# A change to a kernel

A Trainium2 kernel in Tile for eight cores. Each change is traced through the code before it is run; then its result is given, and at the end why.

## The inputs

From the reference program:

~~~python
D_MODEL = 2048
BATCH = 1
SEQ = 256
DEPTH = 2
N_EVEN = (DEPTH + 1) // 2
N_ODD = DEPTH // 2
EPS = 1e-6
D_FF = 4 * D_MODEL
GROUP_DIM = 128
D_A = D_MODEL // 2
D_B = D_MODEL - D_A
N_A_GROUPS = D_A // GROUP_DIM
CHUNK = 128
CONV_WIDTH = 31
D_AB_IN = 2 * D_A + 2 * D_B
N_HEADS = 16
Q_RANK = 512
KV_RANK = 512
NOPE_DIM = 128
ROPE_DIM = 64
V_DIM = 128
QK_DIM = NOPE_DIM + ROPE_DIM
D_MLA_IN = Q_RANK + KV_RANK + ROPE_DIM
ROPE_THETA = 10000.0
Q_BLOCK = 128
ATTN_SCALE = QK_DIM ** -0.5
kernel_name = "hybrid_sgu_conv_mla_adaln_trunk"
_drawn_inputs = setup_float32
def setup_float32(seed: int = 0) -> dict:
    key = jax.random.key(0)
    ks = jax.random.split(key, 32)
    f = jnp.float32
    nrm = lambda k, shp, sc: jax.random.normal(k, shp, f) * sc
    d = D_MODEL
    return {
        "x": nrm(ks[0], (BATCH, SEQ, d), 1.0),
        "c": nrm(ks[1], (BATCH, d), 1.0),
        "norm1_g": 1.0 + nrm(ks[2], (DEPTH, d), 0.02),
        "norm2_g": 1.0 + nrm(ks[3], (DEPTH, d), 0.02),
        "ada_w": nrm(ks[4], (DEPTH, d, 6 * d), 0.5 * d ** -0.5),
        "ada_b": nrm(ks[5], (DEPTH, 6 * d), 0.01),
        "mlp_w1": nrm(ks[6], (DEPTH, d, D_FF), d ** -0.5),
        "mlp_w2": nrm(ks[7], (DEPTH, D_FF, d), D_FF ** -0.5),
        "ab_w_in": nrm(ks[8], (N_EVEN, d, D_AB_IN), d ** -0.5),
        "sgu_norm_g": 1.0 + nrm(ks[9], (N_EVEN, N_A_GROUPS, GROUP_DIM), 0.02),
        "sgu_w": nrm(ks[10], (N_EVEN, N_A_GROUPS, CHUNK, CHUNK), CHUNK ** -0.5),
        "sgu_b": 1.0 + nrm(ks[11], (N_EVEN, N_A_GROUPS, CHUNK), 0.02),
        "conv_w": nrm(ks[12], (N_EVEN, CONV_WIDTH, D_B), CONV_WIDTH ** -0.5),
        "conv_b": nrm(ks[13], (N_EVEN, D_B), 0.01),
        "conv_ln_g": 1.0 + nrm(ks[14], (N_EVEN, D_B), 0.02),
        "conv_ln_b": nrm(ks[15], (N_EVEN, D_B), 0.01),
        "ab_w_out": nrm(ks[16], (N_EVEN, D_A + D_B, d), (D_A + D_B) ** -0.5),
        "mla_w_in": nrm(ks[17], (N_ODD, d, D_MLA_IN), d ** -0.5),
        "mla_q_norm_g": 1.0 + nrm(ks[18], (N_ODD, Q_RANK), 0.02),
        "mla_kv_norm_g": 1.0 + nrm(ks[19], (N_ODD, KV_RANK), 0.02),
        "mla_w_uq": nrm(ks[20], (N_ODD, Q_RANK, N_HEADS * QK_DIM), Q_RANK ** -0.5),
        "mla_w_ukv": nrm(ks[21], (N_ODD, KV_RANK, N_HEADS * (NOPE_DIM + V_DIM)), KV_RANK ** -0.5),
        "mla_q_head_g": 1.0 + nrm(ks[22], (N_ODD, QK_DIM), 0.02),
        "mla_k_head_g": 1.0 + nrm(ks[23], (N_ODD, QK_DIM), 0.02),
        "mla_w_out": nrm(ks[24], (N_ODD, N_HEADS * V_DIM, d), (N_HEADS * V_DIM) ** -0.5),
    }
def setup_float32(seed=0):
    import zlib
    import numpy as np
    out = dict(_drawn_inputs(seed))
    spreads = {}
    factors = {'norm1_g': 8.0,
     'norm2_g': 4.595,
     'sgu_norm_g': 24.179,
     'sgu_b': 8.0,
     'conv_b': 64.0,
     'conv_ln_g': 64.0,
     'conv_ln_b': 64.0,
     'mla_q_norm_g': 30.126,
     'mla_kv_norm_g': 34.966,
     'mla_q_head_g': 31.25,
     'mla_k_head_g': 27.158}
    for name, (base, spread) in spreads.items():
        noise = np.random.default_rng([zlib.crc32(name.encode()), seed]).standard_normal(out[name].shape)
        drawn = base * np.exp(spread * noise) if base else spread * noise
        out[name] = __import__('jax').numpy.asarray(drawn.astype(out[name].dtype))
    for name, factor in factors.items():
        out[name] = (out[name] * factor).astype(out[name].dtype)
    return out
def setup_inputs():
    return {k: jnp.asarray(v).astype(jnp.bfloat16) for k, v in setup_float32(0).items()}
~~~

## The kernel

This version passes the check below. Parts that the changes do not touch are left out, as marked.

~~~python
import numpy as np
import concourse.bass as bass
from concourse import mybir
T = ("core_a", "core_b", "hbm")
G = [list(range(8))]
F32 = mybir.dt.float32
F16 = mybir.dt.float16
BF = mybir.dt.bfloat16
FR = mybir.dt.float32r
AF = mybir.ActivationFunctionType
OP = mybir.AluOpType
AX = mybir.AxisListType
EPS = 1e-6
XS = 1.0 / 16.0
SCALE = 192 ** -0.5
ORDER = """
tab p p p a05 vec a11 g0 r0 r0 p p p p a10 sh1 p p g1 f0 f0 f0 f0 f0 w r1 r1 i0 f1 f1 i0 f1 f1 f1 w i0 i0 wr late w
b0 b0 b0 b0 i1 b0 w i1 b0 w i1 i1 a12 w b0 a14 w b0 b0 b0 b0 b0 b0 b1 b1 b1 b1 a13 sh2 w n0 n0 n0 b1 b1
d0 m0 m0 m0 m0 b1 b1 m0 m0 b1 b1 b1 b1 b1 m0 m0 n1 m0 n1 m0 n1 m0 m0 d1 m0
x0 q0 q0 q0 q0 m1 m1 m1 m1 m1 m1 m1 m1 m1 a15 x1 q0 q0 gb q0 q0 q0 q1 z0 q1 z0 q1 z0 q1 z0 q1 q1 z1 q1 q1 z1 q1 z1 z1
"""
CUTS = [13,13,44,46,48,49,82,92,93,95,99,103,145,145,145,145,145]
def input_shard_spec():
    return {
        "x": (None, None, T),
        "norm1_g": (None, T),
        "norm2_g": (None, T),
        "mlp_w1": (None, None, T),
        "mlp_w2": (None, T, None),
        "sgu_norm_g": (None, T, None),
        "sgu_w": (None, T, None, None),
        "sgu_b": (None, T, None),
        "conv_w": (None, None, T),
        "conv_b": (None, T),
        "conv_ln_g": (None, T),
        "conv_ln_b": (None, T),
        "mla_w_in": (None, T, None),
        "mla_w_uq": (None, None, T),
        "mla_w_ukv": (None, None, T),
        "mla_w_out": (None, T, None),
    }
def _rope_tables():
    inv = 10000.0 ** (-np.arange(0, 64, 2, dtype=np.float32) / np.float32(64))
    ang = np.arange(256, dtype=np.float32)[:, None] * inv.astype(np.float32)[None, :]
    co, si = np.cos(ang).astype(np.float32), np.sin(ang).astype(np.float32)
    return np.concatenate([co, co], 1), np.concatenate([-si, si], 1)
def kernel(tc, ins, outs):
    from contextlib import ExitStack
    with ExitStack() as es:
        _body(tc, ins, outs, es)
def _body(tc, ins, outs, es):
    nc = tc.nc
    ins = {k: v[tuple(slice(None) for _ in v.shape)] for k, v in ins.items()}
    out = outs[0]
    dve, act, pool, pe, sp = nc.vector, nc.scalar, nc.gpsimd, nc.tensor, nc.sync
    cpool = es.enter_context(tc.sbuf_pool(name="const", bufs=1))
    wp = es.enter_context(tc.sbuf_pool(name="wts", bufs=1))
    ap_ = es.enter_context(tc.sbuf_pool(name="acts", bufs=2))
    psp = es.enter_context(tc.psum_pool(name="psp", bufs=8))
    def acc(shape):
        return psp.tile(shape, F32, name="acc", tag="ps")
    def sm(shape, dt=F32):
        return psp.tile(shape, dt, name="sm", tag="ps")
    wdmas, plan, gates, cuts = [], [], [], list(CUTS)
    depth = {}
    def sync_on(d, other, why):
        tc.add_manual_dep(d.ins, other.ins.name,
                          mybir.DependencyInfo(mybir.DependencyClass.Sync, mybir.DependencyReason.DATA), reason=why)
    def wload(dst, src, q):
        d = sp.dma_start(out=dst, in_=src)
        if len(wdmas) >= q:
            sync_on(d, wdmas[-q], "bounded weight queue")
        while gates:
            sync_on(d, gates.pop(), "behind an exchange")
        wdmas.append(d)
    def emit(n):
        for _ in range(n):
            if plan:
                plan.pop(0)[1]()
    def need(key):
        while any(k == key for k, _ in plan):
            emit(1)
    def gate(ins_):
        gates.append(ins_)
        emit(cuts.pop(0) - len(wdmas))
    pid = sp.partition_id()
    pida = act.partition_id()
    cin = cpool.tile([128, 16], BF, name="cin")
    act.dma_start(out=cin[:], in_=ins["c"][0].rearrange("(p k) -> p k", k=16))
    xin = cpool.tile([128, 2, 256], BF, name="xin")
    act.dma_start(out=xin[:], in_=ins["x"][0].rearrange("(h t) f -> t h f", t=128))
    rowa = cpool.tile([32, 128], BF, name="rowa")
    act.dma_start(out=rowa[0:4, :], in_=ins["norm1_g"].rearrange("l (j p) -> (l j) p", p=128))
    act.dma_start(
        out=rowa[8:32, :],
        in_=ins["ada_b"].rearrange("l (c s) -> (l c) s", c=6)[:, bass.ds(pida * 256, 256)].rearrange(
            "a (j p) -> a j p", p=128))
    act.dma_start(out=rowa[4:8, :], in_=ins["norm2_g"].rearrange("l (j p) -> (l j) p", p=128))
    rowb = cpool.tile([35, 128], BF, name="rowb")
    rowc = cpool.tile([12, 128], BF, name="rowc")
    vc = cpool.tile([128, 13], F32, name="vc")
    sguw = cpool.tile([128, 128], BF, name="sguw")
    sgub = cpool.tile([128, 128], BF, name="sgub")
    co, si = _rope_tables()
    coT = nc.inline_tensor(np.ascontiguousarray(np.concatenate([co.T, co.T], 0)), name="rope_cos_t")
    siT = nc.inline_tensor(np.ascontiguousarray(np.concatenate([si.T, si.T], 0)), name="rope_sin_t")
    cos_t = cpool.tile([128, 256], F32, name="cos_t")
    sin_t = cpool.tile([128, 256], F32, name="sin_t")
    cos_f = cpool.tile([128, 2, 16], F32, name="cos_f")
    sin_f = cpool.tile([128, 2, 16], F32, name="sin_f")
    act.dma_start(out=cos_f[:], in_=coT[:, :].rearrange("p (h t) -> p h t", h=2)[:, :, bass.ds(pida * 16, 16)])
    act.dma_start(out=sin_f[:], in_=siT[:, :].rearrange("p (h t) -> p h t", h=2)[:, :, bass.ds(pida * 16, 16)])
    def small_loads_ab():
        pool.dma_start(out=rowb[0:31, :], in_=ins["conv_w"][0])
        pool.dma_start(out=rowb[31:32, :], in_=ins["sgu_norm_g"][0])
        pool.dma_start(out=rowb[32:33, :], in_=ins["conv_b"])
        pool.dma_start(out=rowb[33:34, :], in_=ins["conv_ln_g"])
        pool.dma_start(out=rowb[34:35, :], in_=ins["conv_ln_b"])
        pool.dma_start(out=sguw[:], in_=ins["sgu_w"][0, 0])
        pool.dma_start(out=sgub[:], in_=ins["sgu_b"][0].to_broadcast((128, 128)))
    def small_loads_mla():
        pool.dma_start(out=rowc[0:4, :], in_=ins["mla_q_norm_g"][0].rearrange("(m p) -> m p", p=128))
        pool.dma_start(out=rowc[4:8, :], in_=ins["mla_kv_norm_g"][0].rearrange("(m p) -> m p", p=128))
        pool.dma_start(out=rowc[8:9, 0:64], in_=ins["mla_k_head_g"][:, 128:192])
        pool.dma_start(out=rowc[8:9, 64:128], in_=ins["mla_k_head_g"][:, 128:192])
        pool.dma_start(out=rowc[9:10, :], in_=ins["mla_q_head_g"][:, 0:128])
        pool.dma_start(out=rowc[10:11, :], in_=ins["mla_k_head_g"][:, 0:128])
        pool.dma_start(out=rowc[11:12, 0:64], in_=ins["mla_q_head_g"][:, 128:192])
        pool.dma_start(out=rowc[11:12, 64:128], in_=ins["mla_q_head_g"][:, 128:192])
    tiles = {}
    def later(key, name, shape, tag, bufs, parts, q):
        n = parts(None)
        for i in range(n):
            def go(i=i):
                if i == 0:
                    tiles[key] = wp.tile(shape, BF, name=name, tag=tag, bufs=bufs)
                dst, src = parts(tiles[key], i)
                wload(dst, src, q)
            plan.append((key, go))
    def load_ada(l, c, q=3):
        src = ins["ada_w"][l].rearrange("(p k) f -> p k f", k=16)
        def parts(t, i=None):
            if t is None:
                return 4
            return t[:, 4 * i:4 * i + 4, :], src[:, 4 * i:4 * i + 4, bass.ds(pid * 256 + c * 2048, 256)]
        later(("ada", l, c), "ada", [128, 16, 256], "ada", 4, parts, q)
    diag2 = [wp.tile([128, 16, 128], BF, name="diag", tag="w2", bufs=8) for _ in range(2)]
    absrc = ins["ab_w_in"][0].rearrange("(k p) (c f) -> p k c f", p=128, c=4)
    def load_abin(c, k8):
        def parts(t, i=None):
            if t is None:
                return 4
            k, m = 4 * (i // 2), i % 2
            return (t[:, k:k + 4, m, :], absrc[:, 8 * k8 + k:8 * k8 + k + 4, 2 * c + m, bass.ds(pid * 128, 128)])
        later(("abin", c, k8), "abin", [128, 8, 2, 128], "abin", 4, parts, 4)
    def load_rows(key, name, tag, bufs, src, n, q=3):
        def parts(t, i=None):
            if t is None:
                return n
            w = 2048 // n
            return t[:, i * w:(i + 1) * w], src[:, i * w:(i + 1) * w]
        later(key, name, [128, 2048], tag, bufs, parts, q)
    def load_w1(l, ks=range(16)):
        src = ins["mlp_w1"][l].rearrange("(k p) f -> p k f", p=128)
        for k in ks:
            def parts(t, i=None, k=k):
                return 1 if t is None else (t[:], src[:, k, :])
            later(("w1", l, k), "w1", [128, 1024], "w1", 16, parts, 3)
    def load_w2(l, q):
        for k in range(8):
            load_rows(("w2", l, k), "w2", "w2", 8, ins["mlp_w2"][l][k * 128:(k + 1) * 128], 2, q)
    def load_one(key, name, shape, src):
        wsrc = list(src)
        def parts(t, i=None):
            return len(wsrc) if t is None else (wsrc[i][0](t), wsrc[i][1])
        later(key, name, shape, "abin", 4, parts, 3)
    def W(*key):
        need(key)
        return tiles[key]
    load_w1(0, [0])
    load_ada(0, 1, 4)
    load_ada(0, 0, 4)
    for c in (1, 0):
        for k8 in range(2):
            load_abin(c, k8)
    load_ada(0, 2, 4)
    for i in range(2):
        load_rows(("about", i), "about", "about", 2, ins["ab_w_out"][0][bass.ds(pid * 128 + i * 1024, 128), :], 2)
    load_ada(0, 4)
    load_ada(0, 3)
    load_w1(0, range(1, 16))
    load_w2(0, 4)
    load_ada(0, 5)
    load_ada(1, 1)
    load_ada(1, 0)
    wsrc = ins["mla_w_in"][0].rearrange("(j p) f -> p j f", p=128)
    for j in range(2):
# ... lines 198 to 203 left out
    for i in range(2):
        load_rows(("wmo", i), "wmo", "about", 2, ins["mla_w_out"][0][i * 128:(i + 1) * 128], 2)
    plan.append((("rope",), lambda: wload(cos_t[:], coT[:, :], 3)))
    plan.append((("rope",), lambda: wload(sin_t[:], siT[:, :], 3)))
    load_ada(1, 2)
    load_ada(1, 4)
    load_ada(1, 3)
    load_w1(1)
    load_w2(1, 3)
    load_ada(1, 5)
    emit(cuts.pop(0))
    wz = cpool.tile([128, 512], BF, name="wz")
    dve.memset(wz[:], 0.0)
    def warm(n):
        ps = acc([128, 512])
        for _ in range(n):
            pe.matmul(ps[:], lhsT=idb[:], rhs=wz[:], start=True, stop=True)
    id16 = cpool.tile([128, 128], F16, name="id16")
    idb = cpool.tile([128, 128], BF, name="idb")
    id32 = cpool.tile([128, 128], F32, name="id32")
    pool.memset(idb[:], 0.0)
    pool.affine_select(out=idb[:], in_=idb[:], compare_op=OP.not_equal, fill=1.0, base=0,
                       pattern=[[-1, 128]], channel_multiplier=1)
    pool.tensor_copy(out=id16[:], in_=idb[:])
    pool.tensor_copy(out=id32[:], in_=idb[:])
    ones32 = cpool.tile([128, 128], F32, name="ones32")
    dve.memset(ones32[:], 1.0)
    onesr = cpool.tile([128, 128], FR, name="onesr")
    dve.tensor_copy(out=onesr[:], in_=ones32[:])
    onesb = cpool.tile([128, 128], BF, name="onesb")
    dve.memset(onesb[:], 1.0)
    lnc = cpool.tile([128, 1], F32, name="lnc")
    dve.memset(lnc[:], 1.0 / 1024)
    o128 = cpool.tile([128, 128], BF, name="o128")
    dve.tensor_scalar(out=o128[:], in0=ones32[:], scalar1=1.0 / 128, scalar2=None, op0=OP.mult)
    o512 = cpool.tile([128, 128], BF, name="o512")
    dve.tensor_scalar(out=o512[:], in0=ones32[:], scalar1=1.0 / 512, scalar2=None, op0=OP.mult)
    ob64 = cpool.tile([128, 128], BF, name="ob64")
# ... lines 242 to 245 left out
    ln16 = cpool.tile([128, 1], F32, name="ln16")
    dve.memset(ln16[:], float(-np.log(XS)))
    mhalf = cpool.tile([128, 2], F32, name="mhalf")
    dve.memset(mhalf[:, 0:1], -0.5)
    dve.memset(mhalf[:, 1:2], EPS)
    epst = mhalf[:, 1:2]
    maskb = cpool.tile([128, 128], BF, name="maskb")
# ... lines 253 to 255 left out
    perm = cpool.tile([128, 128], FR, name="perm")
# ... lines 257 to 260 left out
    cth = cpool.tile([128, 16], F32, name="cth")
    act.activation(out=cth[:], in_=cin[:], func=AF.Tanh, scale=0.5)
    small_loads_ab()
    ch = cpool.tile([128, 16], F32, name="ch")
    dve.tensor_scalar(out=ch[:], in0=cin[:], scalar1=0.5, scalar2=None, op0=OP.mult)
    cact = cpool.tile([128, 16], F16, name="cact")
# ... lines 267 to 269 left out
    va = cpool.tile([128, 32], F32, name="va")
    dve.tensor_copy(out=va[:], in_=vps[:])
    xT = []
    for h in range(2):
# ... lines 274 to 276 left out
        t = cpool.tile([128, 2, 128], F32, name=f"xT{h}")
        dve.tensor_copy(out=t[:], in_=ps[:])
        xT.append(t)
    def diag(k):
        return diag2[k // 16][:, k % 16, :]
    wst = cpool.tile([128, 128], BF, name="wst")
    vb = cpool.tile([128, 35], F32, name="vb")
    lnh = cpool.tile([128, 2], F32, name="lnh")
    def ab_consts():
        vps2 = sm([128, 35], BF)
        pe.transpose(vps2[:], rowb[:], idb[0:35, 0:35])
        dve.tensor_copy(out=vb[:], in_=vps2[:])
        wps = sm([128, 128], BF)
        pe.transpose(wps[:], sguw[:], idb[:])
        return wps
    def ab_diag(wps):
        for k in range(31):
            if k % 2 == 0:
                act.activation(out=diag(k), in_=idb[:], func=AF.Copy, scale=vb[:, k:k + 1])
            else:
                dve.tensor_scalar(out=diag(k), in0=idb[:], scalar1=vb[:, k:k + 1], scalar2=None, op0=OP.mult)
        dve.tensor_copy(out=wst[:], in_=wps[:])
        pool.affine_select(out=wst[:], in_=wst[:], compare_op=OP.is_ge, fill=0.0, base=0,
                           pattern=[[1, 128]], channel_multiplier=-1)
        dve.tensor_scalar(out=lnh[:], in0=vb[:, 33:35], scalar1=0.5, scalar2=None, op0=OP.mult)
    ybuf = cpool.tile([128, 30 + 256], F16, name="ybuf")
    dve.memset(ybuf[:, 0:30], 0.0)
    mod = [cpool.tile([128, 12], F32, name=f"mod{l}") for l in range(2)]
    der = [cpool.tile([128, 12], F32, name=f"der{l}") for l in range(2)]
    shc = [cpool.tile([128, 4], F16, name=f"shc{l}") for l in range(2)]
    def ada(l, c):
        wt = W("ada", l, c)
        ps = sm([128, 2])
        for j in range(2):
            for k in range(16):
                pe.matmul(ps[:, j:j + 1], lhsT=wt[:, k, j * 128:(j + 1) * 128], rhs=cact[:, k:k + 1],
                          start=(k == 0), stop=(k == 15))
        o = 8 + l * 12 + c * 2
        m = mod[l][:, c * 2:c * 2 + 2]
        dve.tensor_tensor(out=m, in0=ps[:], in1=va[:, o:o + 2], op=OP.add)
        if c in (1, 4):
            g = (0 if c == 1 else 4) + l * 2
            d = der[l][:, c * 2:c * 2 + 2]
            dve.scalar_tensor_tensor(out=d, in0=m, scalar=1.0, in1=va[:, g:g + 2], op0=OP.add, op1=OP.mult)
            dve.tensor_scalar(out=d, in0=d, scalar1=XS, scalar2=None, op0=OP.mult)
        elif c in (0, 3):
            q = 0 if c == 0 else 2
            dve.tensor_copy(out=shc[l][:, q:q + 2], in_=m)
        elif c == 5:
            dve.tensor_scalar(out=der[l][:, 10:12], in0=m, scalar1=64.0, scalar2=None, op0=OP.mult)
    def gs(l, n):
        return der[l][:, 2:4] if n == 1 else der[l][:, 8:10]
    def shf(l, n):
        return shc[l][:, 0:2] if n == 1 else shc[l][:, 2:4]
    def allgather(h, dst, src, pat):
        with tc.collective(replica_groups=G, shared_outs=[dst], sems=1, stream=f"s{h}") as cc:
            inc = cc.remote_dma_broadcast_einops(dst.bitcast(mybir.dt.uint16), src.bitcast(mybir.dt.uint16), remote_sem=cc.sems[0], repeat=pat)
            cc.wait_inc(cc.sems[0], inc, acquire=[dst])
    def alltoall(h, dst, src, pat):
        with tc.collective(replica_groups=G, shared_outs=[dst], sems=1, stream=f"s{h}") as cc:
            inc = cc.remote_dma_broadcast_einops(dst.bitcast(mybir.dt.uint16), src.bitcast(mybir.dt.uint16), remote_sem=cc.sems[0], rearrange=pat)
            cc.wait_inc(cc.sems[0], inc, acquire=[dst])
    pay = []
    for h in range(2):
        t = cpool.tile([128, 262], F16, name=f"pay{h}")
        dve.memset(t[:], 0.0)
        pay.append(t)
    def squares(h):
        sq = ap_.tile([128, 2, 128], BF, name="sq", tag="t5", bufs=9)
        act.activation(out=sq[:], in_=xT[h][:], func=AF.Square)
        return sq
    def stats(h):
        sq = squares(h)
        ps = sm([128, 1])
        for j in range(2):
            pe.matmul(ps[:], lhsT=sq[:, j, :], rhs=onesb[:, 0:1], start=(j == 0), stop=(j == 1))
        act.copy(out=pay[h][:, 260:262].bitcast(F32), in_=ps[:])
    def payload_shift(l, n):
        dve.tensor_copy(out=pay[0][:, 0:260].rearrange("p (j c) -> p j c", c=130)[:, :, 128:129],
                        in_=shf(l, n).unsqueeze(2))
    last = [None]
    def payload(h, l, n):
        x = xT[h]
        p = pay[h]
        g = gs(l, n)
        for j in range(2):
            last[0] = dve.tensor_scalar(out=p[:, j * 130:j * 130 + 128], in0=x[:, j, :], scalar1=g[:, j:j + 1],
                                        scalar2=None, op0=OP.mult)
        return p
    def gather_h(h):
        gate(last[0])
        r = ap_.tile([128, 8, 262], F16, name="hg", tag="hg")
        allgather(h, r[:], pay[h][:], "R p f -> S p R f")
        return r
    def rstd_diag(r):
        st = ap_.tile([128, 4], F32, name="st", tag="st")
        dve.tensor_reduce(out=st[:, 0:1], in_=r[:, :, 260:262].bitcast(F32).rearrange("p r o -> p (r o)"),
                          axis=AX.X, op=OP.add)
        rs = rstd_col(st, 1.0 / 2048)
        dg = ap_.tile([128, 128], FR, name="dg", tag="t5", bufs=9)
        dve.tensor_scalar(out=dg[:], in0=id32[:], scalar1=rs, scalar2=1.0 / XS, op0=OP.mult, op1=OP.mult)
        return dg
    def rstd_bc(dg):
        ps = sm([128, 128])
        pe.matmul(ps[:], lhsT=onesr[:], rhs=dg[:], start=True, stop=True)
        rb = ap_.tile([128, 128], F32, name="rb", tag="rb")
        act.copy(out=rb[:], in_=ps[:])
        return rb
    def rstd_col(st, scale):
        dve.tensor_scalar(out=st[:, 1:2], in0=st[:, 0:1], scalar1=scale, scalar2=EPS, op0=OP.mult, op1=OP.add)
        pool.tensor_tensor(out=st[:, 2:3], in0=st[:, 1:2], in1=mhalf[:, 0:1], op=OP.pow)
        return st[:, 2:3]
    def bc(ap2, n, at=1):
        return ap2.unsqueeze(at).to_broadcast((ap2.shape[0], n, ap2.shape[1]) if at == 1 else (ap2.shape[0], ap2.shape[1], n))
    def kt(r, k):
        return r[:, k // 2, (k % 2) * 130:(k % 2) * 130 + 129]
    def out_proj(h, lhs, rhs, nk, kouter=False):
        y = ap_.tile([128, 16, 128], F16, name="yo", tag="yo")
        banks = {}
        order = [(b, k) for k in range(nk) for b in range(4)] if kouter else [(b, k) for b in range(4) for k in range(nk)]
        for b, k in order:
            if k == 0:
                banks[b] = acc([128, 4, 128])
            for d in range(4):
                dd = b * 4 + d
                pe.matmul(banks[b][:, d, :], lhsT=lhs(k)[:, dd * 128:(dd + 1) * 128], rhs=rhs(k),
                          start=(k == 0 and d == 0), stop=(k == nk - 1 and d == 3))
            if k < nk - 1:
                if (kouter and b == 3) or (not kouter and nk == 8 and k == 3):
                    yield
                continue
            yield
            if b == 3:
                act.copy(out=y[:, 12:14, :], in_=banks[b][:, 0:2])
                lt = dve.tensor_copy(out=y[:, 14:16, :], in_=banks[b][:, 2:4])
            elif b % 2 == 0:
                act.copy(out=y[:, b * 4:(b + 1) * 4, :], in_=banks[b][:])
            else:
                dve.tensor_copy(out=y[:, b * 4:(b + 1) * 4, :], in_=banks[b][:])
        gate(lt)
        r = ap_.tile([128, 8, 2, 128], F16, name="yr", tag="yr", bufs=3)
        alltoall(h, r[:], y[:], "R p (S j) t -> S p R j t")
        yr[h] = r
        yield
    yr = [None, None]
    def resid(h, r, gate):
        ps = resid_mm(r)
        resid_add(h, ps, gate)
    def resid_mm(r):
        ps = sm([128, 2, 128])
        for R in range(8):
            pe.matmul(ps[:], lhsT=id16[:], rhs=r[:, R], start=(R == 0), stop=(R == 7))
        return ps
    def resid_add(h, ps, gate):
        x = xT[h]
        for j in range(2):
            dve.scalar_tensor_tensor(out=x[:, j, :], in0=ps[:, j, :], scalar=gate[:, j:j + 1], in1=x[:, j, :],
                                     op0=OP.mult, op1=OP.add)
    xg = [None, None]
    def gained(h):
        t = ap_.tile([128, 2, 128], F32, name="xg", tag="t1k", bufs=6)
        for j in range(2):
            dve.tensor_scalar(out=t[:, j, :], in0=xT[h][:, j, :], scalar1=der[1][:, 2 + j:3 + j], scalar2=None,
                              op0=OP.mult)
        g = ap_.tile([128, 2], F32, name="gg", tag="gg")
        dve.tensor_tensor(out=g[:], in0=der[0][:, 10:12], in1=der[1][:, 2:4], op=OP.mult)
        xg[h] = (t, g)
    def resid0(h):
        ps = resid_mm(yr[h])
        yield
        t, g = xg[h]
        for j in range(2):
            dve.scalar_tensor_tensor(out=pay[h][:, j * 130:j * 130 + 128], in0=ps[:, j, :], scalar=g[:, j:j + 1],
                                     in1=t[:, j, :], op0=OP.mult, op1=OP.add)
        resid_add(h, ps, der[0][:, 10:12])
        yield
    ab = cpool.tile([128, 2, 2, 128], F16, name="ab")
    mh2 = cpool.tile([128, 2], F32, name="mh2")
    dve.memset(mh2[:], -0.5)
    lneps = cpool.tile([128, 4], F32, name="lneps")
    dve.memset(lneps[:, 0:2], 0.0)
    dve.memset(lneps[:, 2:4], EPS / 8)
    biasab = cpool.tile([128, 4], F32, name="biasab")
    hbias = cpool.tile([128, 1], F32, name="hbias")
    def ab_mm(r, h, c):
        bk = acc([128, 2, 129])
        n = 129 if h == 0 else 128
        for k in range(16):
            for m in range(2):
                pe.matmul(bk[:, m, 0:n], lhsT=W("abin", c, k // 8)[:, k % 8, m, :], rhs=kt(r, k)[:, 0:n],
                          start=(k == 0 and m == 0), stop=(k == 15 and m == 1))
        return bk
    def ab_evac(h, c, b, rb):
        if h == 0:
            act.copy(out=biasab[:, 2 * c:2 * c + 2], in_=b[:, :, 128])
            if c == 1:
                dve.tensor_scalar(out=hbias[:], in0=b[:, 1, 128:129], scalar1=0.5, scalar2=None, op0=OP.mult)
        t = ap_.tile([128, 2, 128], F32, name="abt", tag="t1k", bufs=6)
        dve.tensor_tensor(out=t[:], in0=b[:, :, 0:128], in1=bc(rb[:], 2), op=OP.mult)
        return t
    def ab_glu(h, t):
        sg = ap_.tile([128, 128], F32, name="sg", tag="t5", bufs=9)
        act.activation(out=sg[:], in_=t[:, 1, :], func=AF.Tanh, scale=0.5, bias=hbias[:])
        dve.tensor_scalar(out=sg[:], in0=sg[:], scalar1=0.5, scalar2=0.5, op0=OP.mult, op1=OP.add)
        dve.scalar_tensor_tensor(out=ybuf[:, 30 + h * 128:158 + h * 128], in0=t[:, 0, :], scalar=biasab[:, 2:3],
                                 in1=sg[:], op0=OP.add, op1=OP.mult)
    yc = cpool.tile([128, 2, 2, 128], F32, name="yc")
    def ab_conv(h):
        cps = sm([128, 128])
        for k in range(31):
            pe.matmul(cps[:], lhsT=diag(k), rhs=ybuf[:, h * 128 + k:h * 128 + k + 128], start=(k == 0), stop=(k == 30))
        act.activation(out=yc[:, 0, h], in_=cps[:], func=AF.Identity, bias=vb[:, 32:33])
        act.activation(out=yc[:, 1, h], in_=cps[:], func=AF.Square, bias=vb[:, 32:33])
    def ab_stats():
        sps = sm([128, 4])
        for h in range(2):
            for i in range(2):
                pe.matmul(sps[:, 2 * i + h:2 * i + h + 1], lhsT=yc[:, i, h, :], rhs=lnc[:, 0:1], start=True, stop=True)
        sp_ = ap_.tile([128, 8], F16, name="lnp", tag="lnp")
        dve.tensor_tensor(out=sp_[:].bitcast(F32), in0=sps[:], in1=lneps[:], op=OP.add)
        lr = ap_.tile([128, 8, 8], F16, name="lnr", tag="lnr")
        allgather(0, lr[:], sp_[:], "R p f -> S p R f")
        return lr
    def ab_sgu(h, t):
        uv = ap_.tile([128, 2, 128], F16, name="uv", tag="t5", bufs=9)
        act.activation(out=uv[:, 1, :], in_=t[:, 1, :], func=AF.Gelu_apprx_tanh, bias=biasab[:, 1:2])
        yield
        vp = sm([128, 128], F16)
        pe.transpose(vp[:], uv[:, 1, :], id16[:])
        st = ap_.tile([128, 4], F32, name="st", tag="st")
        vsq = ap_.tile([128, 128], F32, name="vsq", tag="t5", bufs=9)
        act.activation(out=vsq[:], in_=vp[:], func=AF.Square, accum_out=st[:, 0:1])
        act.activation(out=uv[:, 0, :], in_=t[:, 0, :], func=AF.Gelu_apprx_tanh, bias=biasab[:, 0:1])
        rv = rstd_col(st, 1.0 / 128)
        yield
        vn = ap_.tile([128, 128], F16, name="vn", tag="t5", bufs=9)
        dve.tensor_scalar(out=vn[:], in0=vp[:], scalar1=rv, scalar2=None, op0=OP.mult)
        mp = sm([128, 128])
        pe.matmul(mp[:], lhsT=vn[:], rhs=wst[:], start=True, stop=True)
        yield
        mx = ap_.tile([128, 128], F32, name="mx", tag="t5", bufs=9)
        dve.scalar_tensor_tensor(out=mx[:], in0=mp[:], scalar=vb[:, 31:32], in1=sgub[:], op0=OP.mult, op1=OP.add)
        dve.tensor_tensor(out=ab[:, 0, h, :], in0=mx[:], in1=uv[:, 0, :], op=OP.mult)
        yield
    def ab_ln1(lr):
        s4 = ap_.tile([128, 4], F32, name="s4", tag="s4")
        dve.tensor_reduce(out=s4[:], in_=lr[:].bitcast(F32).rearrange("p r s -> p s r"), axis=AX.X, op=OP.add)
        v = ap_.tile([128, 4], F32, name="v4", tag="v4")
        for h in range(2):
            dve.scalar_tensor_tensor(out=v[:, h:h + 1], in0=s4[:, h:h + 1], scalar=s4[:, h:h + 1], in1=s4[:, 2 + h:3 + h],
                                     op0=OP.mult, op1=OP.subtract)
        dve.tensor_scalar(out=v[:, 0:2], in0=v[:, 0:2], scalar1=-1.0, scalar2=EPS, op0=OP.mult, op1=OP.max)
        pool.tensor_tensor(out=v[:, 2:4], in0=v[:, 0:2], in1=mh2[:], op=OP.pow)
        return s4, v
    def ab_ln2(h, s4, v):
        dg = ap_.tile([128, 2, 128], FR, name="dg2", tag="t1k", bufs=6)
        dve.tensor_scalar(out=dg[:, 0, :], in0=id32[:], scalar1=v[:, 2 + h:3 + h], scalar2=None, op0=OP.mult)
        dve.tensor_scalar(out=dg[:, 1, :], in0=id32[:], scalar1=v[:, 2 + h:3 + h], scalar2=s4[:, h:h + 1],
                          op0=OP.mult, op1=OP.mult)
        ps = sm([128, 2, 128])
        pe.matmul(ps[:], lhsT=onesr[:], rhs=dg[:], start=True, stop=True)
        return ps
    def ab_ln3(h, ps):
        z = ap_.tile([128, 128], F32, name="z", tag="t5", bufs=9)
        dve.scalar_tensor_tensor(out=z[:], in0=yc[:, 0, h, :], scalar=lnh[:, 0:1], in1=ps[:, 0, :],
                                 op0=OP.mult, op1=OP.mult)
        z2 = ap_.tile([128, 128], F32, name="z2", tag="t5", bufs=9)
        dve.scalar_tensor_tensor(out=z2[:], in0=ps[:, 1, :], scalar=lnh[:, 0:1], in1=z[:],
                                 op0=OP.mult, op1=OP.subtract)
        th = ap_.tile([128, 128], F32, name="th", tag="t5", bufs=9)
        lt = act.activation(out=th[:], in_=z2[:], func=AF.Tanh, scale=-1.0, bias=lnh[:, 1:2])
        z3 = ap_.tile([128, 128], F32, name="z3", tag="t5", bufs=9)
        dve.tensor_scalar(out=z3[:], in0=z2[:], scalar1=-1.0, scalar2=lnh[:, 1:2], op0=OP.mult, op1=OP.add)
        return lt, th, z3
    def ab_ln4(h, th, z3):
        dve.scalar_tensor_tensor(out=ab[:, 1, h, :], in0=th[:], scalar=1.0, in1=z3[:], op0=OP.add, op1=OP.mult)
    bias1 = [cpool.tile([128, 8], F32, name=f"bias1_{l}") for l in range(2)]
    aa = [None, None]
    GR = {0: [(0, 3), (3, 6), (6, 8)], 1: [(0, 4), (4, 8)]}
    def mlp1_mm(h, l, r, ps, m0, m1, k):
        n = 129 if h == 0 else 128
        for m in range(m0, m1):
            pe.matmul(ps[:, m - m0, :], lhsT=W("w1", l, k)[:, m * 128:(m + 1) * 128], rhs=kt(r, k)[:, 0:n],
                      start=(k == 0 and m == m0), stop=(k == 15 and m == m1 - 1))
    def mlp1_evac(h, l, a, rb, ps, m0, m1):
        if h == 0:
            dve.tensor_scalar(out=bias1[l][:, m0:m1], in0=ps[:, :, 128], scalar1=0.125, scalar2=None, op0=OP.mult)
        t = ap_.tile([128, m1 - m0, 128], F32, name="mt", tag="t2k", bufs=2)
        dve.tensor_tensor(out=t[:], in0=ps[:, :, 0:128], in1=bc(rb[:], m1 - m0), op=OP.mult)
        u = ap_.tile([128, m1 - m0, 128], F16, name="mu_", tag="t1k", bufs=6)
        for m in range(m0, m1):
            act.activation(out=u[:, m - m0, :], in_=t[:, m - m0, :], func=AF.Relu, scale=0.125,
                           bias=bias1[l][:, m:m + 1])
        dve.tensor_tensor(out=a[:, m0:m1, :], in0=u[:], in1=u[:], op=OP.mult)
    def mlp1(h, l, dg):
        a = ap_.tile([128, 8, 128], F16, name="a", tag="a")
# ... lines 573 to 575 left out
        for g, (m0, m1) in enumerate(GR[h]):
# ... lines 577 to 586 left out
    def mlp1_both(l, dg, lead=4):
        banks = []
        for h in range(2):
            aa[h] = ap_.tile([128, 8, 128], F16, name="a", tag="a")
# ... lines 591 to 606 left out
        for g, (m0, m1) in enumerate(GR[1]):
            mlp1_evac(1, l, aa[1], rb[1], banks[1][g], m0, m1)
    xtok, gateb = [], []
    def final_prep(h):
        ps = sm([128, 256])
        for j in range(2):
            pe.transpose(ps[:, j * 128:(j + 1) * 128], xT[h][:, j, :], id32[:])
        t = ap_.tile([128, 256], F32, name="xtok", tag="t1k", bufs=6)
        act.copy(out=t[:], in_=ps[:])
        return t
    def gate_prep():
        dg = ap_.tile([128, 2, 128], FR, name="dg2", tag="t1k", bufs=6)
        for j in range(2):
            dve.tensor_scalar(out=dg[:, j, :], in0=id32[:], scalar1=der[1][:, 10 + j:11 + j], scalar2=None, op0=OP.mult)
        ps = sm([128, 256])
        pe.matmul(ps[:], lhsT=onesr[:], rhs=dg[:].rearrange("p j t -> p (j t)"), start=True, stop=True)
        t = ap_.tile([128, 256], F32, name="gateb", tag="t1k", bufs=6)
        act.copy(out=t[:], in_=ps[:])
        gateb.append(t)
    fin = [[None, None], [None, None]]
    def mlp2_tok(h):
        a = aa[h]
        y = ap_.tile([128, 2, 8, 128], F16, name="yo", tag="yo")
        wv = [W("w2", 1, k)[:].rearrange("p (s j c) -> p s j c", s=8, j=2) for k in range(8)]
        for j in range(2):
# ... lines 632 to 639 left out
            r = ap_.tile([128, 8, 128], F16, name="yrj", tag="yr", bufs=3)
# ... lines 641 to 643 left out
    def final(h):
        og = ap_.tile([128, 8, 2, 128], BF, name="og", tag="hg")
        for j in range(2):
# ... lines 647 to 651 left out
            t = ap_.tile([128, 128], F32, name="ft", tag="t5", bufs=9)
            dve.tensor_tensor(out=t[:], in0=ps[:], in1=gateb[0][:, j * 128:(j + 1) * 128], op=OP.mult)
            o = ap_.tile([128, 128], BF, name="ot", tag="ot")
# ... lines 655 to 660 left out
    def mlp2(h, l, kouter=False):
        a = aa[h]
        return out_proj(h, lambda k: W("w2", l, k), lambda k: a[:, k, :], 8, kouter)
    W9 = 9 * 16
    PW = W9 + 32 + 10
    kT = cpool.tile([128, 2, 256], F16, name="kT")
    krz = cpool.tile([128, 2, 256], F16, name="krz")
    pool.memset(krz[:], 0.0)
    vt = cpool.tile([128, 2, 2, 128], F16, name="vt")
    mbias = cpool.tile([128, 10], F32, name="mbias")
    ln1 = []
    pls, crs = [None, None], [None, None]
    wqr = cpool.tile([128, 4, 128], BF, name="wqr")
    def mla_front(h):
# ... lines 675 to 677 left out
        pl = ap_.tile([128, 8, PW], F16, name="pl", tag="pl", bufs=1)
        pool.memset(pl[:, :, PW - 1:PW] if h == 0 else pl[:, :, W9 + 32:PW], 0.0)
        def evac(eng, bk, b, q0, q1):
            o = pl[:, :, b * 48 + q0 * 16:b * 48 + q1 * 16].rearrange("p s (m t) -> p s m t", t=16)
            return eng(out=o, in_=bk[:, q0:q1, 0:128].rearrange("p m (s t) -> p s m t", t=16))
# ... lines 683 to 704 left out
        r = ap_.tile([128, 8, PW], F16, name="plr", tag="yr", bufs=3)
# ... lines 706 to 709 left out
    def mla_mid(h):
        r = pls[h]
        ps = sm([128, PW])
        for R in range(8):
# ... lines 714 to 718 left out
        ms = ap_.tile([128, 16], F32, name="ms", tag="ms")
        dve.tensor_reduce(out=ms[:], in_=r[:, :, W9:W9 + 32].bitcast(F32).rearrange("p r t -> p t r"),
                          axis=AX.X, op=OP.add)
        ln1.append(act.activation(out=ms[:], in_=ms[:], func=AF.Ln, scale=1.0 / 2048, bias=epst))
# ... lines 723 to 726 left out
        c = ap_.tile([128, 9, 16], F32, name="c9", tag="c9")
        dve.tensor_tensor(out=c[:], in0=ps[:, 0:W9].rearrange("p (m t) -> p m t", t=16), in1=bc(ms[:], 9), op=OP.mult)
        dve.tensor_tensor(out=c[:], in0=c[:], in1=bc(mbias[:, 0:9], 16, at=2), op=OP.add)
        c2 = ap_.tile([128, 9, 16], BF, name="c92", tag="c92")
        act.activation(out=c2[:], in_=c[:], func=AF.Square)
        cg = ap_.tile([128, 9, 16], F32, name="cg", tag="cg")
# ... lines 733 to 741 left out
        r2 = ap_.tile([128, 3, 16], F32, name="r2", tag="r2")
        act.activation(out=r2[:], in_=p2[:], func=AF.Ln, bias=epst)
        act.activation(out=r2[:], in_=r2[:], func=AF.Exp, scale=-0.5)
        cn = ap_.tile([128, 9, 16], F16, name="cn", tag="cn")
        kr = ap_.tile([128, 16], FR, name="kr", tag="kr")
# ... lines 747 to 752 left out
        kr1 = ap_.tile([128, 16], F32, name="kr1", tag="kr1")
        dve.tensor_tensor(out=kr1[:], in0=kr[:].bitcast(F32), in1=cos_f[:, h, :], op=OP.mult)
        kr2 = ap_.tile([128, 16], F32, name="kr2", tag="kr2")
        dve.tensor_tensor(out=kr2[:], in0=p3[:], in1=sin_f[:, h, :], op=OP.mult)
        gate(dve.tensor_tensor(out=cn[:, 8, :], in0=kr1[:], in1=kr2[:], op=OP.add))
        cr = ap_.tile([128, 8, 9, 16], F16, name="cr", tag="cr")
# ... lines 759 to 761 left out
    def mla_back(h):
# ... lines 763 to 774 left out
        sk = ap_.tile([128, 2, 128], BF, name="sk", tag="t1k", bufs=6)
# ... lines 776 to 782 left out
        sq = ap_.tile([128, 3, 128], BF, name="sq3", tag="t15", bufs=2)
        act.activation(out=sq[:], in_=pq[:], func=AF.Square)
        q0 = ap_.tile([128, 128], FR, name="q0", tag="t5", bufs=9)
# ... lines 786 to 789 left out
        cT = ap_.tile([128, 4, 128], F16, name="cT", tag="cT")
# ... lines 791 to 793 left out
        rk = ap_.tile([128, 2, 128], F32, name="rk", tag="t1k", bufs=6)
        act.activation(out=rk[:], in_=nk_[:], func=AF.Ln, bias=epst)
        act.activation(out=rk[:], in_=rk[:], func=AF.Exp, scale=-0.5)
        nq_ = acc([128, 3, 128])
        pe.matmul(nq_[:, 0:2, :], lhsT=o128[:], rhs=sq[:, 0:2, :], start=True, stop=True)
        pe.matmul(nq_[:, 2, :], lhsT=ob64[:], rhs=sq[:, 2, :], start=True, stop=True)
# ... lines 800 to 805 left out
        rq = ap_.tile([128, 3, 128], F32, name="rq", tag="t15", bufs=2)
        act.activation(out=rq[:], in_=nq_[:], func=AF.Ln, bias=epst)
        act.activation(out=rq[:], in_=rq[:], func=AF.Exp, scale=-0.5)
        q1 = ap_.tile([128, 128], F32, name="q1", tag="t5", bufs=9)
        dve.tensor_tensor(out=q1[:], in0=q0[:].bitcast(F32), in1=cos_t[:, hs], op=OP.mult)
        q2 = ap_.tile([128, 128], F32, name="q2", tag="t5", bufs=9)
        dve.tensor_tensor(out=q2[:], in0=pr_[:], in1=sin_t[:, hs], op=OP.mult)
        dve.tensor_tensor(out=q1[:], in0=q1[:], in1=q2[:], op=OP.add)
        dve.tensor_tensor(out=kT[:, :, hs], in0=pk[:], in1=rk[:], op=OP.mult)
        act.copy(out=vt[:, h, :, :], in_=pv[:])
        qT = ap_.tile([128, 3, 128], F16, name="qT", tag="t1k", bufs=6)
        dve.scalar_tensor_tensor(out=qT[:, 0:2, :], in0=pq[:, 0:2, :], scalar=vc[:, 12:13], in1=rq[:, 0:2, :],
# ... lines 818 to 820 left out
        mxx = ap_.tile([128, 2], F32, name="mxx", tag="mxx")
        sums = ap_.tile([128, 2], F32, name="sme", tag="sme")
        pr = ap_.tile([128, 2, 256], F16, name="pr", tag="t1k", bufs=6)
        pT = ap_.tile([128, 2, 2, 128], F16, name="pT", tag="t1k", bufs=6)
        oT = ap_.tile([128, 2, 128], F16, name="oT", tag="t5", bufs=9)
        for e in range(2):
            sc = acc([128, nk])
            pe.matmul(sc[:], lhsT=qT[:, e, :], rhs=kT[:, e, 0:nk], start=True, stop=False)
            pe.matmul(sc[:], lhsT=qT[:, 2, :], rhs=krz[:, e, 0:nk], start=False, stop=False)
# ... lines 830 to 836 left out
        for e in range(2):
            dve.reciprocal(out=sums[:, e:e + 1], in_=sums[:, e:e + 1])
            dr = ap_.tile([128, 128], F16, name="dr", tag="t5", bufs=9)
            dve.tensor_scalar(out=dr[:], in0=id16[:], scalar1=sums[:, e:e + 1], scalar2=None, op0=OP.mult)
            tp = sm([128, nb, 128])
            for b in range(nb):
                pe.matmul(tp[:, b, :], lhsT=pr[:, e, b * 128:(b + 1) * 128], rhs=dr[:], start=True, stop=True)
            (act.copy if e == 0 else dve.tensor_copy)(out=pT[:, e, 0:nb, :], in_=tp[:])
        yield
        for e in range(2):
            op_ = sm([128, 128])
            for b in range(nb):
                pe.matmul(op_[:], lhsT=vt[:, b, e, :], rhs=pT[:, e, b, :], start=(b == 0), stop=(b == nb - 1))
            (act.copy if e == 0 else dve.tensor_copy)(out=oT[:, e, :], in_=op_[:])
        yield
        for _ in out_proj(h, lambda k: W("wmo", k), lambda k: oT[:, k, :], 2):
            yield
    H = range(2)
    rr = [None, None]
    def next_h(h, l, n):
        stats(h)
        payload(h, l, n)
        rr[h] = gather_h(h)
    def step(g, n=1):
        for _ in range(n):
            next(g)
    def drain(g):
        for _ in g:
            pass
    E = mybir.EngineType
    es.enter_context(tc.manual_schedule(engines={E.PE, E.Activation, E.DVE, E.SP}))
    for h in H:
        stats(h)
    wps = ab_consts()
    ada(0, 1)
    for h in H:
        payload(h, 0, 1)
    ada(0, 0)
    payload_shift(0, 1)
    for h in H:
        rr[h] = gather_h(h)
    ab_diag(wps)
    dg = rstd_diag(rr[0])
    bk0 = ab_mm(rr[0], 0, 1)
    rb0 = rstd_bc(dg)
    dg = rstd_diag(rr[1])
    ab_glu(0, ab_evac(0, 1, bk0, rb0))
    bk1 = ab_mm(rr[1], 1, 1)
    rb1 = rstd_bc(dg)
    ab_glu(1, ab_evac(1, 1, bk1, rb1))
    ab_conv(0)
    ab_conv(1)
    bk0 = ab_mm(rr[0], 0, 0)
    lr = ab_stats()
    t0 = ab_evac(0, 0, bk0, rb0)
    g0 = ab_sgu(0, t0)
    step(g0)
    bk1 = ab_mm(rr[1], 1, 0)
    step(g0)
    g1 = ab_sgu(1, ab_evac(1, 0, bk1, rb1))
    s4, v4 = ab_ln1(lr)
    step(g1)
    step(g0)
    step(g1)
    ada(0, 2)
    lp0 = ab_ln2(0, s4, v4)
    step(g0)
    step(g1)
    lp1 = ab_ln2(1, s4, v4)
    lt0, th0, z0 = ab_ln3(0, lp0)
    step(g1)
    o0 = out_proj(0, lambda k: W("about", k), lambda k: ab[:, k, 0, :], 2, kouter=True)
    step(o0)
    ab_ln4(0, th0, z0)
    lt1, th1, z1 = ab_ln3(1, lp1)
    step(o0)
    ab_ln4(1, th1, z1)
    drain(o0)
    drain(out_proj(1, lambda k: W("about", k), lambda k: ab[:, k, 1, :], 2))
    for c in (4, 3):
        ada(0, c)
    payload_shift(0, 2)
    for h in H:
        resid(h, yr[h], mod[0][:, 4:6])
        next_h(h, 0, 2)
    small_loads_mla()
    dgs = [rstd_diag(rr[h]) for h in H]
    mlp1_both(0, dgs)
    drain(mlp2(0, 0, kouter=True))
    def vecs():
        vps3 = sm([128, 12], BF)
        pe.transpose(vps3[:], rowc[:], idb[0:12, 0:12])
        dve.tensor_copy(out=vc[:, 0:12], in_=vps3[:])
        dve.tensor_tensor(out=vc[:, 12:13], in0=vc[:, 9:10], in1=vc[:, 10:11], op=OP.mult)
    def wrope():
        dve.tensor_copy(out=wqr[:].rearrange("p m (e f) -> p m e f", f=64),
                        in_=W("wuq")[:].rearrange("p m (e f) -> p m e f", f=192)[:, :, :, 128:192])
    late_ok = [False]
    def late_loads():
        late_ok[0] = True
    def after_mla(h):
        ps = resid_mm(yr[h])
        yield
        resid_add(h, ps, mod[1][:, 4:6])
        yield
        next_h(h, 1, 2)
        yield
    pre = []
    def table():
        pre.append(act.preload_act_table_set("natural_log_exp_and_others"))
    def dg_of(h):
        dgs[h] = rstd_diag(rr[h])
    gens = {"r0": resid0(0), "r1": resid0(1), "n0": after_mla(0), "n1": after_mla(1), "p": mlp2(1, 0), "i0": mla_mid(0), "i1": mla_mid(1), "f0": mla_front(0), "f1": mla_front(1),
            "b0": mla_back(0), "b1": mla_back(1), "m0": mlp1(0, 1, dgs), "m1": mlp1(1, 1, dgs),
            "q0": mlp2_tok(0), "q1": mlp2_tok(1), "z0": final(0), "z1": final(1)}
    acts_ = {"vec": vecs, "wr": wrope, "tab": table, "late": late_loads, "w": lambda: warm(2),
             "a05": lambda: ada(0, 5), "a11": lambda: ada(1, 1), "a10": lambda: ada(1, 0), "a12": lambda: ada(1, 2),
             "a14": lambda: ada(1, 4), "a13": lambda: ada(1, 3), "a15": lambda: ada(1, 5),
             "sh1": lambda: payload_shift(1, 1), "sh2": lambda: payload_shift(1, 2),
             "g0": lambda: gained(0), "g1": lambda: gained(1),
             "d0": lambda: dg_of(0), "d1": lambda: dg_of(1),
             "x0": lambda: xtok.append(final_prep(0)), "x1": lambda: xtok.append(final_prep(1)), "gb": gate_prep}
    for tok in ORDER.split():
        if tok in gens:
            next(gens[tok])
        else:
            acts_[tok]()
    for g in gens.values():
        assert next(g, g) is g, "a stage is not finished"
~~~

## The check

Each version is built for the chip and then run in the instruction-level simulator with its race detector on. The run must end, and the outputs must be finite and agree with the reference within bounds. A version can fail by a data race, a semaphore race, a deadlock, NaN or inf, wrong values, a read of memory that it has not written, or a refusal by the build. The simulator fills memory that was never written with NaN and refuses most reads of bytes that still belong to an earlier tile. Tile gives a tile its slot at its first write; tiles of one tag take their slots in the order in which the code first writes them, while other ready work may be reordered; a deadlock over slots is found when the kernel is built.

## Change 1, to the kernel above

~~~diff
--- before.py
+++ after.py
@@ -19,7 +19,7 @@
 d0 m0 m0 m0 m0 b1 b1 m0 m0 b1 b1 b1 b1 b1 m0 m0 n1 m0 n1 m0 n1 m0 m0 d1 m0
 x0 q0 q0 q0 q0 m1 m1 m1 m1 m1 m1 m1 m1 m1 a15 x1 q0 q0 gb q0 q0 q0 q1 z0 q1 z0 q1 z0 q1 z0 q1 q1 z1 q1 q1 z1 q1 z1 z1
 """
-CUTS = [13,13,44,46,48,49,82,92,93,95,99,103,145,145,145,145,145]
+CUTS = [11,11,13,15,36,38,40,42,79,84,88,93,97,103,137,137,137,137,137]
 def input_shard_spec():
     return {
         "x": (None, None, T),
@@ -27,6 +27,7 @@
         "norm2_g": (None, T),
         "mlp_w1": (None, None, T),
         "mlp_w2": (None, T, None),
+        "ab_w_in": (None, None, T),
         "sgu_norm_g": (None, T, None),
         "sgu_w": (None, T, None, None),
         "sgu_b": (None, T, None),
@@ -108,6 +109,12 @@
     sin_t = cpool.tile([128, 256], F32, name="sin_t")
     cos_f = cpool.tile([128, 2, 16], F32, name="cos_f")
     sin_f = cpool.tile([128, 2, 16], F32, name="sin_f")
+    ownc = np.zeros((128, 8, 2), np.float32)
+    ownc[:, :4, 0] = 1.0
+    ownc[:, 4:, 1] = 1.0
+    ownT = nc.inline_tensor(ownc.reshape(128, 16), name="own_half")
+    own = cpool.tile([128, 2], F32, name="own")
+    act.dma_start(out=own[:], in_=ownT[:, bass.ds(pida * 2, 2)])
     act.dma_start(out=cos_f[:], in_=coT[:, :].rearrange("p (h t) -> p h t", h=2)[:, :, bass.ds(pida * 16, 16)])
     act.dma_start(out=sin_f[:], in_=siT[:, :].rearrange("p (h t) -> p h t", h=2)[:, :, bass.ds(pida * 16, 16)])
     def small_loads_ab():
@@ -145,14 +152,13 @@
             return t[:, 4 * i:4 * i + 4, :], src[:, 4 * i:4 * i + 4, bass.ds(pid * 256 + c * 2048, 256)]
         later(("ada", l, c), "ada", [128, 16, 256], "ada", 4, parts, q)
     diag2 = [wp.tile([128, 16, 128], BF, name="diag", tag="w2", bufs=8) for _ in range(2)]
-    absrc = ins["ab_w_in"][0].rearrange("(k p) (c f) -> p k c f", p=128, c=4)
-    def load_abin(c, k8):
+    absrc = ins["ab_w_in"][0].rearrange("(k p) f -> p k f", p=128)
+    def load_abin(q):
         def parts(t, i=None):
             if t is None:
-                return 4
-            k, m = 4 * (i // 2), i % 2
-            return (t[:, k:k + 4, m, :], absrc[:, 8 * k8 + k:8 * k8 + k + 4, 2 * c + m, bass.ds(pid * 128, 128)])
-        later(("abin", c, k8), "abin", [128, 8, 2, 128], "abin", 4, parts, 4)
+                return 2
+            return t[:, 2 * i:2 * i + 2, :], absrc[:, 4 * q + 2 * i:4 * q + 2 * i + 2, :]
+        later(("abin", q), "abin", [128, 4, 512], "abin", 4, parts, 4)
     def load_rows(key, name, tag, bufs, src, n, q=3):
         def parts(t, i=None):
             if t is None:
@@ -178,11 +184,10 @@
         need(key)
         return tiles[key]
     load_w1(0, [0])
+    load_ada(0, 0, 4)
     load_ada(0, 1, 4)
-    load_ada(0, 0, 4)
-    for c in (1, 0):
-        for k8 in range(2):
-            load_abin(c, k8)
+    for q in range(4):
+        load_abin(q)
     load_ada(0, 2, 4)
     for i in range(2):
         load_rows(("about", i), "about", "about", 2, ins["ab_w_out"][0][bass.ds(pid * 128 + i * 1024, 128), :], 2)
@@ -299,6 +304,9 @@
         pool.affine_select(out=wst[:], in_=wst[:], compare_op=OP.is_ge, fill=0.0, base=0,
                            pattern=[[1, 128]], channel_multiplier=-1)
         dve.tensor_scalar(out=lnh[:], in0=vb[:, 33:35], scalar1=0.5, scalar2=None, op0=OP.mult)
+    owni = cpool.tile([128, 2, 128], F16, name="owni")
+    for q in range(2):
+        dve.tensor_scalar(out=owni[:, q, :], in0=id16[:], scalar1=own[:, q:q + 1], scalar2=None, op0=OP.mult)
     ybuf = cpool.tile([128, 30 + 256], F16, name="ybuf")
     dve.memset(ybuf[:, 0:30], 0.0)
     mod = [cpool.tile([128, 12], F32, name=f"mod{l}") for l in range(2)]
@@ -458,13 +466,36 @@
     dve.memset(lneps[:, 2:4], EPS / 8)
     biasab = cpool.tile([128, 4], F32, name="biasab")
     hbias = cpool.tile([128, 1], F32, name="hbias")
-    def ab_mm(r, h, c):
-        bk = acc([128, 2, 129])
-        n = 129 if h == 0 else 128
+    def ab_mm(r, h):
+        n = 129 - h
+        groups = [(0, 2), (2, 4)] if h == 0 else [(0, 4)]
+        banks = [acc([128, m1 - m0, n]) for m0, m1 in groups]
         for k in range(16):
-            for m in range(2):
-                pe.matmul(bk[:, m, 0:n], lhsT=W("abin", c, k // 8)[:, k % 8, m, :], rhs=kt(r, k)[:, 0:n],
-                          start=(k == 0 and m == 0), stop=(k == 15 and m == 1))
+            for bk, (m0, m1) in zip(banks, groups):
+                for m in range(m0, m1):
+                    pe.matmul(bk[:, m - m0, :], lhsT=W("abin", k // 4)[:, k % 4, m * 128:(m + 1) * 128],
+                              rhs=kt(r, k)[:, 0:n], start=(k == 0 and m == m0), stop=(k == 15 and m == m1 - 1))
+        return banks
+    def ab_share(h, banks):
+        n = 129 - h
+        y = ap_.tile([128, 8, 130], F16, name="aby", tag="yo")
+        yv = y[:].rearrange("p (d m) f -> p d m f", d=2)
+        b0, b1 = (banks[0][:], banks[1][:]) if h == 0 else (banks[0][:, 0:2], banks[0][:, 2:4])
+        def dup(b):
+            return b.unsqueeze(1).to_broadcast((128, 2, 2, n))
+        act.copy(out=yv[:, :, 0:2, 0:n], in_=dup(b0))
+        lt = dve.tensor_copy(out=yv[:, :, 2:4, 0:n], in_=dup(b1))
+        gate(lt)
+        r = ap_.tile([128, 8, 130], F16, name="abr", tag="yr", bufs=3)
+        alltoall(h, r[:], y[:].rearrange("p s f -> p (s f)"), "R p (S f) -> S p R f")
+        return r
+    def ab_own(h, c, r):
+        n = 129 - h
+        bk = acc([128, 2, n])
+        for m in range(2):
+            for q in range(2):
+                pe.matmul(bk[:, m, :], lhsT=owni[:, q, :], rhs=r[:, 2 * (2 * c + m) + q, 0:n],
+                          start=(m == 0 and q == 0), stop=(m == 1 and q == 1))
         return bk
     def ab_evac(h, c, b, rb):
         if h == 0:
@@ -485,8 +516,11 @@
         cps = sm([128, 128])
         for k in range(31):
             pe.matmul(cps[:], lhsT=diag(k), rhs=ybuf[:, h * 128 + k:h * 128 + k + 128], start=(k == 0), stop=(k == 30))
+            if k == 10:
+                yield
         act.activation(out=yc[:, 0, h], in_=cps[:], func=AF.Identity, bias=vb[:, 32:33])
         act.activation(out=yc[:, 1, h], in_=cps[:], func=AF.Square, bias=vb[:, 32:33])
+        yield
     def ab_stats():
         sps = sm([128, 4])
         for h in range(2):
@@ -868,43 +902,48 @@
     for h in H:
         stats(h)
     wps = ab_consts()
+    ada(0, 0)
+    payload_shift(0, 1)
     ada(0, 1)
     for h in H:
         payload(h, 0, 1)
-    ada(0, 0)
-    payload_shift(0, 1)
-    for h in H:
         rr[h] = gather_h(h)
+    warm(8)
     ab_diag(wps)
-    dg = rstd_diag(rr[0])
-    bk0 = ab_mm(rr[0], 0, 1)
-    rb0 = rstd_bc(dg)
-    dg = rstd_diag(rr[1])
-    ab_glu(0, ab_evac(0, 1, bk0, rb0))
-    bk1 = ab_mm(rr[1], 1, 1)
-    rb1 = rstd_bc(dg)
-    ab_glu(1, ab_evac(1, 1, bk1, rb1))
-    ab_conv(0)
-    ab_conv(1)
-    bk0 = ab_mm(rr[0], 0, 0)
+    dgs = [rstd_diag(rr[0])]
+    bk0 = ab_mm(rr[0], 0)
+    rb0 = rstd_bc(dgs[0])
+    r0 = ab_share(0, bk0)
+    dgs.append(rstd_diag(rr[1]))
+    bk1 = ab_mm(rr[1], 1)
+    rb1 = rstd_bc(dgs[1])
+    r1 = ab_share(1, bk1)
+    p1, p0 = ab_own(0, 1, r0), ab_own(0, 0, r0)
+    ab_glu(0, ab_evac(0, 1, p1, rb0))
+    c0 = ab_conv(0)
+    step(c0)
+    g0 = ab_sgu(0, ab_evac(0, 0, p0, rb0))
+    step(g0)
+    p1, p0 = ab_own(1, 1, r1), ab_own(1, 0, r1)
+    ab_glu(1, ab_evac(1, 1, p1, rb1))
+    step(c0)
+    step(g0)
+    c1 = ab_conv(1)
+    step(c1)
+    g1 = ab_sgu(1, ab_evac(1, 0, p0, rb1))
+    step(c1)
     lr = ab_stats()
-    t0 = ab_evac(0, 0, bk0, rb0)
-    g0 = ab_sgu(0, t0)
-    step(g0)
-    bk1 = ab_mm(rr[1], 1, 0)
-    step(g0)
-    g1 = ab_sgu(1, ab_evac(1, 0, bk1, rb1))
-    s4, v4 = ab_ln1(lr)
     step(g1)
     step(g0)
     step(g1)
-    ada(0, 2)
-    lp0 = ab_ln2(0, s4, v4)
     step(g0)
     step(g1)
+    step(g1)
+    ada(0, 2)
+    s4, v4 = ab_ln1(lr)
+    lp0 = ab_ln2(0, s4, v4)
     lp1 = ab_ln2(1, s4, v4)
     lt0, th0, z0 = ab_ln3(0, lp0)
-    step(g1)
     o0 = out_proj(0, lambda k: W("about", k), lambda k: ab[:, k, 0, :], 2, kouter=True)
     step(o0)
     ab_ln4(0, th0, z0)
~~~

### Trace

1. The hunks in the diff's order.
 - `CUTS`: 17 entries become 19.
 - Shard spec: `ab_w_in` is split on its last axis, so each core holds 4096/8 = 512 columns.
 - New `own` [128,2] F32, loaded by an ACT DMA from `ownT`.
 - `load_abin(q)`: four [128,4,512] BF tiles, tag "abin", two DMAs each.
 - Plan order: ada (0,0) comes before (0,1), then four abin tiles.
 - New `owni` [128,2,128] F16.
 - `ab_mm` computes all four column groups. New `ab_share` uses tags "yo" and "yr" plus an alltoall. New `ab_own` uses a PSUM bank.
 - `ab_conv` becomes a generator with two yields.
 - Main sequence: reordered, with `warm(8)` and two exchanges added.

2. `CUTS` and the weight plan.
 - Pops in order: initial 11; gathers 11 and 13; `ab_share` 15 and 36; `out_proj` 38 and 40; `next_h` 42 and 79. Two new gates match two new entries.
 - Plan counts: w1 1, ada 8 (9), abin 8 (17), ada(0,2) 21, about 25, ada(0,4) 29, ada(0,3) 33, w1 48, w2 64.
 - Does a cut below the count do harm? `ab_mm(rr[0], 0)` needs all four abin tiles and brings the count to 17. `emit(15 - 17)` then runs `range(-2)`, which is empty.
 - At 36 only free slots are taken: the ada tag has 4 bufs, and (0,3) reuses the slot of (0,0), whose reads come earlier. No cycle here.

3. The routing of columns. Are the right groups delivered?
 - Old core D used columns (2c+m)*1024 + D*128, which is global group 8(2c+m) + D.
 - Core s now holds groups 4s..4s+3. Its local m is block s//2, destination 4(s%2)+m.
 - `yv` slot d*4+m carries local m for both d, so destination D gets local D%4 from every source. The valid source for block b is 2b + (D//4).
 - `ownc[:, :4, 0] = 1.0` and `ownc[:, 4:, 1] = 1.0` give core 2 own = (1,0) and core 5 own = (0,1).
 - `r[:, 2 * (2 * c + m) + q, 0:n]` for c=1, m=1 reads sources 6 and 7. The selection is right.

4. `own` and `owni`: who writes them first? `act.dma_start(out=own[:], ...)` precedes the `owni` multiply, `id16` is filled by Pool before that, and Tile orders both by tile. `scalar1=own[:, q:q + 1]` is an F32 pointer scalar in SBUF. Both matmul operands in `ab_own` are F16. Nothing open.

5. PSUM in `ab_mm` and `ab_own`.
 - h=0: two banks of 2*129 = 258 fp32. h=1: one bank of 4*128 = 512 fp32, exactly 2 KiB.
 - `start` is set only at k=0 and m==m0. The Trainium skill's PSUM page says `first_mm` clears the written bits of the whole bank, so the other columns' first matmuls overwrite; this is the idiom used here.
 - `ab_own` starts only at m=0, q=0; m=1, q=0 finds clear bits and overwrites, and q=1 adds. Correct.
 - `dup(b0)` reads [128,2,2,n] from PSUM on ACT and `dup(b1)` on DVE. For h=1 both read one bank; the Tile dependency by bank serialises the two engines.

6. `ab_share`: are all bytes that the exchange sends written?
 - `y = ap_.tile([128, 8, 130], F16, name="aby", tag="yo")` has 130 columns per slot.
 - Writers: `yv[:, :, 0:2, 0:n]` and `yv[:, :, 2:4, 0:n]`, with n = 129 - h.
 - h=0, n=129: slots 0, 1, 4, 5 by ACT and 2, 3, 6, 7 by DVE, columns 0..128. Column 129 of all eight slots has no writer.
 - h=1, n=128: columns 0..127 are written; columns 128 and 129 of all eight slots have no writer.
 - Reader: `alltoall(h, r[:], y[:].rearrange("p s f -> p (s f)"), "R p (S f) -> S p R f")` covers 8*130 = 1040 elements, every column. Slot 0 has element 129 unwritten, slot 4 element 649, and slot 7 the last, element 1039.
 - Could an earlier tile have written them? "yo" has two slots. The only other user of the tag before this is none: `out_proj` and `mlp2_tok` come later in the program. These are the first two tiles of the tag, one per slot, so the bytes were never written.
 - Could a memset elsewhere cover them? None names `aby`. By contrast `pay` is zeroed whole by `dve.memset(t[:], 0.0)`, and `pl` has `pool.memset(pl[:, :, PW - 1:PW] if h == 0 else pl[:, :, W9 + 32:PW], 0.0)` on just its pad. `out_proj`'s y fills all 16 blocks, and `lnp` is written in full.
 - The transfer therefore reads 8 unwritten F16 elements per partition for h=0 and 16 for h=1, on every schedule.

7. Does the pad reach arithmetic? `ab_own` reads `0:n` only, so columns 129 (h=0) and 128..129 (h=1) of `r` stay out of the matmul. The output would not become NaN; the fault is the exchange's own read of unwritten source bytes.

8. Remaining places.
 - "yr" has 3 bufs: r0, r1, yr[0], then yr[1] takes r0's slot, which `ab_own(0, ...)` has finished reading. No cycle.
 - PSUM tag "ps", 8 slots: the peak near `p1, p0 = ab_own(1, ...)` is p1, p0 consumed for half 0, cps of c0, and two new banks. It fits.
 - Generators: `ab_sgu` yields four times; g0 is stepped once, once, then twice; g1 four times, so `ab[:, 0, h, :]` is written before `out_proj`. c0 and c1 are each stepped twice, so `yc` is complete before `ab_stats`.
 - `payload_shift(0, 1)` still precedes both gathers, after `ada(0, 0)` fills `shc`.
 - `ab_evac` for h=0 reads column 128, present since n=129; `biasab` is filled for c=1 and c=0 before the h=1 uses.
 - Space: "abin" tiles stay 2048 elements, `aby` at 2080 bytes is below the 4096-byte "yo" slot, and `owni` adds 512 bytes. Growth is small.

9. Weighing. Routing, accumulation, slots and cuts all close. One fault stands, certain on every schedule: the first `alltoall` in `ab_share(0, bk0)` sends column 129 of each slot, which nothing wrote. Since later reads skip those columns, wrong values are not expected; the refusal of the read itself is. The forecast is a read of never-written memory.

Verdict before the run: it reads memory that it has not written, or goes out of bounds (chance of passing: 13 in 100).

### Result

The version read memory that it had not written, or went out of bounds.

~~~text
concourse.bass_interp.WorkerFailure: Worker process crashed during simulation: 1 (exit code 1), 2 (exit code 1)
Worker 1 raised RuntimeError: Attempt to read data for sbuf tensor aby_488 (id: 82) accessed memory that's partially uninitialized
(The other workers' errors are in this exception's `raised`, and on stderr.)
~~~

## Trying a fix

Step 6 found this fault: worker 1's message names `aby_488`, which is `y` in `ab_share`, as partially uninitialized. The pad `n:130` of each slot needs a writer before `alltoall`. One `memset` serves both halves and keeps the 130-column layout; step 6 clears the other payloads.

~~~diff
--- before.py
+++ after.py
@@ -480,4 +480,5 @@
         n = 129 - h
         y = ap_.tile([128, 8, 130], F16, name="aby", tag="yo")
+        pool.memset(y[:, :, n:130], 0.0)
         yv = y[:].rearrange("p (d m) f -> p d m f", d=2)
         b0, b1 = (banks[0][:], banks[1][:]) if h == 0 else (banks[0][:, 0:2], banks[0][:, 2:4])
~~~

The memset fills column 129 for h=0 and columns 128 and 129 for h=1, while the two copies fill `0:n`, so all 1040 elements are written before the send. It names columns disjoint from the copies, reads no PSUM and adds no tile; `mla_front` already pads `pl` this way. What remains is a fault hidden behind the first exchange, in slot reuse, the reordered exchanges or the values; routing and accumulation recount correctly, so a pass is likely. Chance of passing: 85 in 100.

The patched version passed the check.

The pass confirms that the unwritten pad was the fault and that the `memset` cures it; the patched version was not run on a chip. The patch gives up nothing of the change: the exchange still sends the padding, now zeros. Making `y` and `r` `n` columns wide would, by the printed code, also leave no sent element unwritten. "step 6 clears the other payloads" is too wide: step 6 names `pay`, `pl`, `out_proj`'s y and `lnp`, not `cn` or `mlp2_tok`'s y.

## Why change 1 failed

An exchange like those here (`alltoall` or `allgather`) reads every element of the source that it is given, so each needs a writer, even one that no receiver uses. The rule comes from the check described above. Before the change there was no `ab_share`: `ab_mm` computed each core's own columns, and its results went from PSUM to `ab_evac` without an exchange.

On a chip (not run) the pad would carry stale bytes into `r`, but `ab_own` reads only `0:n`, so by the printed code no result would change: only the checker objects.

The trace in hindsight. The forecast was right, and by the right cause. Step 6 decided it, by setting the copies' `0:n` against the whole-tile send; its counts of the elements hold. Step 7's reading that the pad never reaches arithmetic agrees with `ab_own`.

Step 8's count of the generators holds: g0 is stepped twice before `lr = ab_stats()` and twice after it, and g1 four times after it, so each reaches the last of its four yields.

The error was raised during simulation, so the build had already accepted the slots and the space. The failing run does not reach a verdict on the PSUM and routing steps, but the patched version keeps that code and passes.

To carry over. When a change packs a payload tile for an exchange that sends the whole tile, multiply out the tile's shape and compare it with the ranges that its writers cover, padding columns included, for each value of the loop index.
